# A change to a kernel

A Trainium2 kernel in raw Bass. Each change is traced through the code before it is run; then its result is given, and at the end why.

## The inputs

From the reference program:

~~~python
D_MODEL = 1024
BATCH = 1
SEQ = 1024
DEPTH = 1
DEC_BATCH = 8
DEC_SEQ = 8
PAST_LEN = 256
PAGE_SIZE = 128
CONV_WIDTH = D_MODEL // 2
SB_HEADS = 8
SB_HEAD_DIM = 64
SB_WIDTH = SB_HEADS * SB_HEAD_DIM
KSIZE = 3
D_FF = 2816
PLE_DIM = 256
Q_BLOCK = 128
EPS = 1e-6
SB_BIAS_INIT = -6.0
IN_SIZES = [CONV_WIDTH] * 3 + [SB_WIDTH] * 3 + [D_MODEL] * 2
N_IN = sum(IN_SIZES)
IN_SPLITS = np.cumsum(IN_SIZES)[:-1].tolist()
kernel_name = "gated_shortconv_stickbreaking_convffn_decode_step"
_drawn_inputs = setup_inputs
def setup_inputs(seed: int = 0) -> dict:
    key = jax.random.key(seed)
    ks = iter(jax.random.split(key, 40))
    f32 = jnp.float32
    n_pages = PAST_LEN // PAGE_SIZE
    n_used = DEC_BATCH * n_pages
    n_pool = n_used + n_used // 4
    def nrm(shape, scale=1.0):
        return jax.random.normal(next(ks), shape, f32) * scale
    def gain(shape):
        return 1.0 + 0.05 * jax.random.normal(next(ks), shape, f32)
    x_prompt = nrm((BATCH, SEQ, D_MODEL))
    x_sample = nrm((DEC_BATCH, DEC_SEQ, D_MODEL))
    cache_k = nrm((DEPTH, n_pool, PAGE_SIZE, SB_HEADS, SB_HEAD_DIM))
    cache_v = nrm((DEPTH, n_pool, PAGE_SIZE, SB_HEADS, SB_HEAD_DIM))
    state_conv = nrm((DEPTH, DEC_BATCH, KSIZE - 1, CONV_WIDTH))
    state_ffn_conv = nrm((DEPTH, DEC_BATCH, KSIZE - 1, 2 * D_FF))
    page_table = jax.random.permutation(next(ks), n_pool)[:n_used].reshape(DEC_BATCH, n_pages).astype(jnp.int32)
    p_prompt = nrm((DEPTH, BATCH, SEQ, PLE_DIM))
    p_sample = nrm((DEPTH, DEC_BATCH, DEC_SEQ, PLE_DIM))
    return {
        "x_prompt": x_prompt, "x_sample": x_sample,
        "cache_k": cache_k, "cache_v": cache_v,
        "state_conv": state_conv, "state_ffn_conv": state_ffn_conv,
        "page_table": page_table, "p_prompt": p_prompt, "p_sample": p_sample,
        "g_pre_mix": gain((DEPTH, D_MODEL)),
        "w_in": nrm((DEPTH, D_MODEL, N_IN), D_MODEL ** -0.5),
        "w_conv_a": nrm((DEPTH, KSIZE, CONV_WIDTH), KSIZE ** -0.5),
        "w_a": nrm((DEPTH, CONV_WIDTH, D_MODEL), CONV_WIDTH ** -0.5),
        "w_b": nrm((DEPTH, SB_WIDTH, D_MODEL), SB_WIDTH ** -0.5),
        "sb_bias": SB_BIAS_INIT + nrm((DEPTH, SB_HEADS), 0.1),
        "w_o": nrm((DEPTH, D_MODEL, D_MODEL), D_MODEL ** -0.5),
        "g_post_mix": gain((DEPTH, D_MODEL)),
        "g_pre_ffn": gain((DEPTH, D_MODEL)),
        "w_up": nrm((DEPTH, D_MODEL, 2 * D_FF), D_MODEL ** -0.5),
        "w_conv_f": nrm((DEPTH, KSIZE, 2 * D_FF), KSIZE ** -0.5),
        "b_conv_f": nrm((DEPTH, 2 * D_FF), 0.01),
        "w_down": nrm((DEPTH, D_FF, D_MODEL), D_FF ** -0.5),
        "g_post_ffn": gain((DEPTH, D_MODEL)),
        "w_ple": nrm((DEPTH, PLE_DIM, D_MODEL), PLE_DIM ** -0.5),
        "g_ple_gate": gain((DEPTH, D_MODEL)),
        "w_ple_gate": nrm((DEPTH, D_MODEL, D_MODEL), D_MODEL ** -0.5),
        "g_post_ple": gain((DEPTH, D_MODEL)),
    }
def setup_inputs(seed=0):
    import zlib
    import numpy as np
    out = dict(_drawn_inputs(seed))
    spreads = {}
    factors = {'sb_bias': 8.0, 'b_conv_f': 7.739, 'g_ple_gate': 5.719}
    for name, (base, spread) in spreads.items():
        noise = np.random.default_rng([zlib.crc32(name.encode()), seed]).standard_normal(out[name].shape)
        drawn = base * np.exp(spread * noise) if base else spread * noise
        out[name] = __import__('jax').numpy.asarray(drawn.astype(out[name].dtype))
    for name, factor in factors.items():
        out[name] = (out[name] * factor).astype(out[name].dtype)
    return out
~~~

## The kernel

This version passes the check below. Parts that the changes do not touch are left out, as marked.

~~~python
from contextlib import ExitStack, contextmanager
import concourse.bass as bass
from concourse import mybir
F32 = mybir.dt.float32
F32R = mybir.dt.float32r
I32 = mybir.dt.int32
ALU = mybir.AluOpType
ACT = mybir.ActivationFunctionType
ds = bass.ds
P = 128
D = 1024
KD = D // P
SEQ = 1024
NB, NT = 8, 8
NS = NB * NT
TOK = SEQ + NS
GROUPS = [(0, 384), (384, 384), (768, 320)]
NG = 3
BLK = SEQ // P
CW = 512
NC4 = CW // P
FF = 2816
NFF = FF // P
PLE = 256
# ... lines 25 to 35 stand in the diff
SLOTS = NSTEP + 3
IN_FILL = 21
PIECES = IN_FILL * KD // SLOTS
# ... lines 39 to 52 stand in the diff
    for units in ([3] * 40 + [6] * 8 + [3] * 8 + [(27, 3)] + [3] * 3 + [3, 3, 12, 12, 3, 3] * 10 + [12] * 2
# ... lines 54 to 63 left out
class Count:
    def __init__(self):
        self.base, self.turn = 0, None
    def at(self, d=0):
        v = self.base + d
        return v if self.turn is None else v + self.turn
    def step(self, k=1):
        self.base += k
        return self.at()
@contextmanager
def loop(eng, n, adds):
    with eng.Fori(0, n) as it:
        before = {c: c.base for c in adds}
        for c, per in adds.items():
            c.turn = it * per
        yield it
        for c, per in adds.items():
            assert c.base - before[c] == per, (list(adds.values()), [x.base - before[x] for x in adds])
            c.turn = None
    for c, per in adds.items():
        c.base = before[c] + n * per
def build(nc, inp, out, gate_spill):
    with ExitStack() as ctx:
        def sem(name):
            return ctx.enter_context(nc.semaphore(name))
        BASE = 16512
        TOP = 229368
        def at(name, shape, offset, dt=F32):
            size = 4
            for x in shape[1:]:
                size *= x
            assert BASE + offset + size <= TOP, (name, offset + size)
            return nc.alloc_sbuf_tensor_at(name, shape, dt, offset=BASE + offset)
# ... lines 97 to 99 left out
            def take(self, name, shape, dt=F32):
                size = 4
                for x in shape[1:]:
                    size *= x
                t = at(name, shape, self.p, dt)
                self.p += (size + 31) // 32 * 32
                assert self.p <= self.end, (name, self.p, self.end)
                return t
# ... lines 108 to 123 left out
        oT = at("oT", [P, NC4, TOK], R2 + NC4 * TOK * 4)
# ... lines 125 to 131 left out
        rs = a.take("rs", [P, TOK])
        ident = a.take("ident", [P, P])
        ones = a.take("ones", [P, P])
# ... lines 135 to 141 stand in the diff
        bias = a.take("bias", [P, 8])
        bias2 = a.take("bias2", [P, 8])
        qbd = a.take("qbd", [P, NB, 2, NT])
# ... lines 145 to 150 left out
        ms, rt = (a.take(n, [P, TOK]) for n in ("ms", "rt"))
        xn2s = a.take("xn2s", [NS, D])
        trif, compf = a.take("trif", [P, P]), a.take("compf", [P, P])
# ... lines 154 to 178 stand in the diff
        mb = [a.take(f"mb{i}", [P, 384]) for i in range(3)]
        a = Region(NORM, RTOP)
        ug, uv = a.take("ug", [P, UW]), a.take("uv", [P, UW])
        cg = a.take("cg", [P, TOK])
# ... lines 183 to 190 left out
        def f(t):
            return t.bitcast(F32)
        banks = [nc.alloc_psum_tensor(f"bank{i}", [P, 512], F32) for i in range(8)]
        ub = banks[0:3]
# ... lines 195 to 202 stand in the diff
        raw_in = [sem("raw_in0"), sem("raw_in1")]
        pk_in = [sem("pk_in0"), sem("pk_in1")]
        pv_in = sem("pv_in")
# ... lines 206 to 209 left out
        stg_out = [sem(f"stg_out{g}") for g in range(NG)]
# ... lines 211 to 223 left out
        a_m = sem("a_m")
# ... lines 225 to 230 stand in the diff
        a_nat = sem("a_nat")
        d_const = sem("d_const")
        d_lo = sem("d_lo")
        d_unit = sem("d_unit")
        d_r = sem("d_r")
# ... lines 236 to 241 stand in the diff
        d_x = sem("d_x")
# ... lines 243 to 249 left out
        p_m = sem("p_m")
        p_sum = sem("p_sum")
        p_s, p_tri, p_comp, p_av = (sem(n) for n in ("p_s", "p_tri", "p_comp", "p_av"))
# ... lines 253 to 279 left out
        IN_COLS = [(3 * CW, P), (4 * CW, P), (5 * CW, P), (CW, P), (2 * CW, P), (0, P),
                   (6 * CW, 2 * P), (6 * CW + P, 2 * P), (6 * CW + D, 2 * P), (6 * CW + D + P, 2 * P)]
        NIN = len(IN_COLS)
# ... lines 283 to 287 left out
        def part(t, g):
            o, w = GROUPS[g]
            return t[..., o:o + w]
# ... lines 291 to 300 left out
        def _(sp):
# ... lines 302 to 349 left out
            def keys(c, q):
                cached(c, q, lambda q, i: pk[:, q % 2, i, :], ck, pk_in[q % 2])
            def values(c, q):
                cached(c, q, lambda q, i: pv[:, 4 * q + i, :], cvv, pv_in)
# ... lines 354 to 474 left out
        def _(pool):
            me = Count()
            def then(ins):
                ins.then_inc(g_self, 1)
                pool.wait_ge(g_self, me.step())
            g = nc.gpsimd
            then(g.memset(ident[:, :], 0.0))
            g.affine_select(out=ident[:, :], in_=ident[:, :], compare_op=ALU.not_equal, fill=1.0, base=0,
                            pattern=[[-1, P]], channel_multiplier=1).then_inc(g_const, 1)
            then(g.memset(ones[:, :], 1.0))
            g.affine_select(out=trif[:, :], in_=ones[:, :], compare_op=ALU.is_ge, fill=0.0, base=0,
# ... lines 486 to 494 stand in the diff
                                 pattern=[[NT, NB], [0, 2], [1, NT]], channel_multiplier=-1))
            g.affine_select(out=new, in_=new, compare_op=ALU.is_ge, fill=FAR, base=0,
                            pattern=[[-NT, NB], [0, 2], [0, NT]], channel_multiplier=1)
            g.memset(qbd[:, :, :, :], 0.0).then_inc(g_const, 1)
# ... lines 499 to 607 left out
        def _(act):
            s_ = nc.scalar
            me = Count()
            job, unit, sqn, mis, rtn = Count(), Count(), Count(), Count(), Count()
# ... lines 612 to 614 left out
            def then(ins):
                ins.then_inc(a_self, 1)
                act.wait_ge(a_self, me.step())
            fld = Count()
# ... lines 619 to 623 left out
            def whi():
# ... lines 625 to 627 left out
                    act.wait_ge(p_unit, ends(job.base - 2))
# ... lines 629 to 636 stand in the diff
                else:
                    act.wait_ge(p_av, done)
                for i, (dst, src) in enumerate(ops(b)):
                    ins = s_.activation(dst, src, ACT.Copy)
                ins.then_inc(a_m, 1)
            def square(src, gr):
# ... lines 643 to 646 left out
                s_.activation(sq[k % 2][:, 0:GROUPS[gr][1]], src, ACT.Square).then_inc(a_sq, 1)
# ... lines 648 to 679 left out
            stn = [Count() for _ in range(NG)]
            for g in range(NG):
                act.sem_inc(stg_out[g], 16)
# ... lines 683 to 695 stand in the diff
                        dst = stg[g][:, :].rearrange("p (b n) -> p b n", n=P)
                    else:
                        dst = vn[:, 3 * g:3 * g + 3, :]
                    def ops(b):
                        b = b[:, 0:384].rearrange("p (b n) -> p b n", n=P)
# ... lines 701 to 707 stand in the diff
                    act.dma_start(o[:, 3 * g:3 * g + nb, ds(c * P, P)], dst[:, 0:nb, :]).then_inc(sm, 16)
                    if g == 2:
                        act.dma_start(os_[:, ds(c * P, P)], dst[0:NS, 2, :]).then_inc(sm, 16)
# ... lines 711 to 717 left out
                for n in range(SLOTS):
                    if n >= 1 and n - 1 < NSTEP:
                        s = n - 1
                        w = step_shape(s)[1]
                        act.wait_ge(d_sp, att.at(s + 1))
                        if s - 2 in COMPS:
# ... lines 724 to 730 stand in the diff
                        act.wait_ge(d_sub, att.at(s + 1))
                        if s >= 2:
                            act.wait_ge(p_av, att.at(s - 1))
# ... lines 734 to 743 stand in the diff
                        act.wait_ge(a_exp, att.at(n + 1))
                        s_.activation(t, t, ACT.Ln, bias=1.0).then_inc(a_ln, 1)
                    if FILL_AT.get(n, 1) % 3 == 0:
# ... lines 747 to 784 stand in the diff
            act.wait_ge(p_unit, ENDS[39])
            act.wait_ge(d_unit, ENDS[39])
            for src, dst in ((cout, ch), (oT, oh)):
                for k in range(NC4):
                    s_.activation(dst[:, k, :], src[:, k, :], ACT.Copy).then_inc(a_xhi, 1)
# ... lines 790 to 793 left out
            def merge(s):
                act.wait_ge(gat_in[s], gn[s].step(32))
                for h in range(2):
                    s_.activation(gat[2 * s + h][:, :], gat[2 * s + h][:, :], ACT.Sigmoid).then_inc(a_sig, 1)
# ... lines 798 to 838 left out
            def rows(pr):
# ... lines 840 to 954 left out
        def _(dve):
            v = nc.vector
            me = Count()
            job, unit, rtn, xhn, msn = Count(), Count(), Count(), Count(), Count()
            def then(ins):
                ins.then_inc(d_self, 1)
                dve.wait_ge(d_self, me.step())
# ... lines 962 to 965 left out
            def bank(gr):
                u = unit.base
                dve.wait_ge(p_unit, unit.step())
                return unit_bank(u)[:, 0:GROUPS[gr][1]]
# ... lines 970 to 997 left out
            for gr in range(NG):
                for k in range(KD):
                    b = bank(gr)
                    dve.wait_ge(a_sq, unit.at())
                    v.tensor_tensor(part(xl[:, k, :], gr), b, part(f(xh[:, k, :]), gr), ALU.subtract).then_inc(d_unit, 1)
# ... lines 1003 to 1009 stand in the diff
                views = [(lambda j: src[:, j:j + SEQ], dsts[0]),
                         (lambda j: src[:, US:UW].rearrange("p (b t) -> p b t", t=NT + 2)[:, :, j:j + NT], dsts[1])]
                for j in range(3):
                    for i, (xv, d) in enumerate(views):
# ... lines 1014 to 1017 left out
                        else:
                            ins = v.scalar_tensor_tensor(out=d, in0=xv(j), scalar=w[j], in1=d, op0=ALU.mult, op1=ALU.add)
                        if j == 2 and i == 1 and done is not None:
                            ins.then_inc(done, 1)
# ... lines 1022 to 1026 left out
            def pair(c):
                v.tensor_copy(bias2[:, 0:2], bias[:, ds(c * 2, 2)])
                then(v.tensor_scalar(bias2[:, 2:4], bias[:, ds(c * 2, 2)], 1 / SCALE, None, ALU.mult))
                mv = fars[:, :].rearrange("p (n h q) -> p n h q", h=2, q=NT)
# ... lines 1031 to 1055 stand in the diff
                    w = GROUPS[gr][1]
# ... lines 1057 to 1062 stand in the diff
                            ins = v.tensor_tensor(d, like(b[:, cols], d), like(part(rs[:, :], gr)[:, cols], d), ALU.mult)
                        ins.then_inc(d_unit, 1)
                    elif kind == 1:
                        scaled(tm1[:, 0:w], b, gr)
                        dve.wait_ge(d_unit, unit.at())
                        for d, cols in padded(uc, gr):
                            then(v.tensor_tensor(d, like(tm1[:, 0:w][:, cols], d), d, ALU.mult))
                        if gr == 2:
                            cc = cout[:, ds(c, 1), :].rearrange("p o t -> p (o t)")
                            wts = [cwt[:, 16 + j:17 + j] for j in range(3)]
                            dve.wait_ge(p_m, pm.at(0))
                            v.tensor_copy(so[:, 0:2], uc[:, SEQ:SEQ + 2])
                            v.tensor_copy(so[:, 2:18].rearrange("p (b t) -> p b t", t=2), us[:, :, NT:NT + 2]).then_inc(d_so, 1)
                            taps.append(conv(uc, split_cols(cc), wts, None, None))
                    elif kind == 2:
                        scaled(tm1[:, 0:w], b, gr)
                        dve.wait_ge(d_unit, unit.at())
                        cc = part(cout[:, ds(c, 1), :].rearrange("p o t -> p (o t)"), gr)
                        then(v.tensor_tensor(cc, cc, tm1[:, 0:w], ALU.mult))
                    else:
                        dve.wait_ge(stg_out[gr], stn[gr].at((16 if gr < 2 else 32) + 16 * (kind - 3)))
                        scaled(stg[gr][:, 0:w], b, gr)
                for n in range(SLOTS):
                    if n >= 1 and n - 1 < NSTEP:
# ... lines 1087 to 1112 stand in the diff
                            wlo()
# ... lines 1114 to 1119 left out
                for gr in range(NG):
                    stn[gr].step(80 if gr < 2 else 96)
            mis.base = pm.base = 2
# ... lines 1123 to 1129 stand in the diff
                for k in range(NC4):
                    dve.wait_ge(a_xhi, xhn.step())
                    v.tensor_tensor(lo[:, k, :], src[:, k, :], f(hi[:, k, :]), ALU.subtract).then_inc(d_xlo, 1)
            sg, mg = Count(), Count()
            def merge(m, s):
                dve.wait_ge(a_sig, sg.at(1))
                for gr in range(NG):
                    b = bank(gr)
                    v.tensor_tensor(ma[gr][:, 0:GROUPS[gr][1]], b, part(gat[2 * s][:, :], gr), ALU.mult).then_inc(d_unit, 1)
# ... lines 1139 to 1146 left out
                for gr in range(NG):
                    dve.wait_ge(a_xhi, xhn.step())
                    hi = part(bh[:, ds(m, 1), :].rearrange("p o t -> p (o t)"), gr)
                    lo = part(bl[:, ds(m, 1), :].rearrange("p o t -> p (o t)"), gr)
# ... lines 1151 to 1207 left out
            def into(u):
                for gr in range(NG):
                    b = bank(gr)
                    for d, cols in padded(u, gr):
                        ins = v.tensor_tensor(d, like(b[:, cols], d), like(part(rs[:, :], gr)[:, cols], d), ALU.mult)
# ... lines 1213 to 1329 left out
        def _(pe):
            t_ = nc.tensor
            job, unit, mis, att, cmp = Count(), Count(), Count(), Count(), Count()
# ... lines 1333 to 1374 left out
            def misc():
                pe.wait_ge(a_m, mis.at(-1))
                b = mb_[mis.base % 2]
                mis.step()
                return b
            pe.wait_ge(g_const, 2)
            def turned(b, src, rows=P):
                return t_.transpose(b, src, ident[0:rows, 0:rows])
# ... lines 1383 to 1390 left out
            for i in range(NG * KD + 2):
# ... lines 1392 to 1398 left out
                if i == KD:
                    pe.wait_ge(const_in, 16 * 7)
                    t_.transpose(mb_[0][:, 0:6 * KD], gnat[:, :], ident[0:6 * KD, 0:6 * KD]).then_inc(p_m, 1)
# ... lines 1402 to 1423 stand in the diff
                    ins.then_inc(p_m, 1)
# ... lines 1425 to 1431 left out
                    past(gr + 1)
# ... lines 1433 to 1475 stand in the diff
                        ins.then_inc(p_tri, 1)
# ... lines 1477 to 1499 stand in the diff
                    if k == 0:
# ... lines 1501 to 1505 left out
                    t_.matmul(b, h, xlo, start=False, stop=False, skip_group_check=True)
                    ins = t_.matmul(b, l, xhi, start=False, stop=(k == KD - 1), skip_group_check=True)
                    if k == KD - 1:
# ... lines 1509 to 1518 stand in the diff
                        piece(*divmod(q, KD))
                    if n < NG - 1:
                        new_rows(vT, 6, n + 1)
                    if n - 2 in COMPS:
# ... lines 1523 to 1533 stand in the diff
                for i, (hi, lo) in enumerate(((ch, cl), (oh, ol))):
                    if not first:
# ... lines 1536 to 1539 left out
                    for k in range(NC4):
                        h, l = tall(s, NC4 * i + k)
                        pe.wait_ge(d_xlo, NC4 * i + k + 1)
# ... lines 1543 to 1668 left out
            for gr in range(NG):
                for k in range(KD):
# ... lines 1671 to 1678 left out
                    for j, bl_ in enumerate(group_blocks(gr)):
                        w = block_rows(bl_)
# ... lines 1681 to 1687 stand in the diff
        "w_up", "w_conv_f", "b_conv_f", "w_down", "g_post_ffn", "w_ple", "g_ple_gate", "w_ple_gate", "g_post_ple"]
_OUTS = [("y_prompt", (1, SEQ, D)), ("y_sample", (NB, NT, D)),
         ("k_prompt", (1, 1, SEQ, 8, 64)), ("v_prompt", (1, 1, SEQ, 8, 64)),
# ... lines 1691 to 1709 left out
~~~

## The check

Each version is built for the chip and then run in the instruction-level simulator with its race detector on. The run must end, and the outputs must be finite and agree with the reference within bounds. A version can fail by a data race, a semaphore race, a deadlock, NaN or inf, wrong values, a read of memory that it has not written, or a refusal by the build. The simulator fills memory that was never written with NaN and refuses most reads of bytes that still belong to an earlier tile. The race detector takes semaphore waits and drains, with what follows from them, as order. Queue order serves between TensorE's matmuls and transposes, except in the row-tile case below; on another engine it does not order a compute instruction's write after an earlier compute instruction's read, whatever the distance. It also counts as data races, when nothing orders them, two engines on one PSUM bank and 32-partition quadrant, reads included; two matmuls from different row tiles of one tiling mode into one bank and quadrant; and two Pool instructions in which different Q7 cores both read or both write the same 16 partitions, the cores being counted from each operand's start partition. A wait on an engine's compute instruction covers its earlier compute instructions. Most reads of SBUF or PSUM bytes last written under another tensor's name are refused, padding included.

## Change 1, to the kernel above

~~~diff
--- before.py
+++ after.py
@@ -25,11 +25,12 @@
 PAGES = 2
 EPS = 1e-6
 SCALE = 64 ** -0.5
-FAR = -1.0e30 / SCALE
+BIG = 1.0e30
+FAR = -BIG / SCALE
 UW = SEQ + 2 + NB * (NT + 2)
 US = SEQ + 2
 GAINS = ["g_pre_mix", "g_post_mix", "g_pre_ffn", "g_post_ffn", "g_ple_gate", "g_post_ple"]
-STEPS = [(h, qh, kb) for h in range(2) for qh in range(2) for kb in range(4 * qh + 3, -1, -1)]
+STEPS = [(qh, kb, h) for qh in range(2) for kb in range(4 * qh + 3, -1, -1) for h in range(2)]
 NPS = len(STEPS)
 NSTEP = NPS + 1
 SAMPLE = NPS
@@ -39,14 +40,15 @@
 assert PIECES * SLOTS == IN_FILL * KD
 AHEAD = 1
 FILL_AT = {(KD * i + KD - 1) // PIECES: i for i in range(IN_FILL)}
-M_ITER = 18
+M_ITER = 16
 PM_ITER = 13
 def step_shape(s):
     if s == SAMPLE:
         return 0, 384, True, True, True
-    h, qh, kb = STEPS[s]
+    qh, kb, _ = STEPS[s]
     q0 = max(kb * P, qh * 512)
     return q0 - qh * 512, qh * 512 + 512 - q0, kb >= 4 * qh, kb == 4 * qh + 3, kb == 0
+LASTS = [s for s in range(NPS) if step_shape(s)[4] and s % 2]
 COMPS = [s for s in range(NSTEP) if not step_shape(s)[4]]
 def job_ends():
     n, ends = KD * NG, []
@@ -135,7 +137,7 @@
         tri = a.take("tri", [P, P], F32R)
         comp = a.take("comp", [P, P], F32R)
         full = a.take("full", [P, P], F32R)
-        far = a.take("far", [P, P])
+        farb = a.take("farb", [P, 2, P])
         fars = a.take("fars", [P, 384])
         bfars = a.take("bfars", [P, 384])
         gains = a.take("gains", [P, 6 * KD])
@@ -154,25 +156,29 @@
         gnat = a.take("gnat", [6 * KD, P])
         brow = a.take("brow", [1, 8])
         a = Region(R2 + ACTS, R3)
-        qT, kT, vT = (a.take(n, [P, TOK]) for n in ("qT", "kT", "vT"))
+        qh, kh = a.take("qh", [P, TOK], F32R), a.take("kh", [P, TOK], F32R)
+        qf, kf = at("qf", [P, TOK], a.p), at("kf", [P, TOK], a.p + TOK * 4)
+        ql, kl = a.take("ql", [P, TOK], F32R), a.take("kl", [P, TOK], F32R)
+        vT = a.take("vT", [P, TOK])
         pk = at("pk", [P, 2, 4, P], a.p - TOK * 4)
         vn = a.take("vn", [P, BLK + 1, P])
         pkT = a.take("pkT", [P, PAGES * NB * P])
         a2 = Region(R3T, RTOP)
         pv = a2.take("pv", [P, PAGES * NB, P])
-        uc = a2.take("uc", [P, UW])
-        tm1 = a.take("tm1", [P, 384])
+        uc = at("uc", [P, UW], a2.p)
         stg = [a2.take(f"stg{i}", [P, 384]) for i in range(NG)]
+        tm1 = a2.take("tm1", [P, 384])
         z = [a2.take(f"z{i}", [P, 512]) for i in range(3)]
-        tt = [a2.take(f"tt{i}", [P, 512]) for i in range(2)]
+        ll = [at(f"ll{i}", [P, 512], a2.p + i * 2048, F32R) for i in range(3)]
+        tt = [a2.take(f"tt{i}", [P, 512]) for i in range(3)]
         lh = [a2.take(f"lh{i}", [P, 512], F32R) for i in range(2)]
-        ll = [a2.take(f"ll{i}", [P, 512], F32R) for i in range(2)]
-        aa = [a.take(f"aa{i}", [P, 512]) for i in range(2)]
-        cwr = a.take("cwr", [2 * NB + 3, P])
-        so = a.take("so", [P, 18])
+        aa = [a2.take(f"aa{i}", [P, 512]) for i in range(2)]
+        cwr = a2.take("cwr", [2 * NB + 3, P])
+        so = a2.take("so", [P, 18])
         sot = a2.take("sot", [2 * NB, 2, P])
         cwt = a2.take("cwt", [P, 19])
-        pgt = a.take("pgt", [1, NB * PAGES], I32)
+        pgt = a2.take("pgt", [1, NB * PAGES], I32)
+        ks = a2.take("ks", [P, NS])
         a = Region(R3T, RTOP)
         gat = [a.take(f"gat{i}", [P, TOK]) for i in range(4)]
         ma = [a.take(f"ma{i}", [P, 384]) for i in range(3)]
@@ -195,8 +201,9 @@
         def unit_bank(u):
             return banks[(u - WIDE0) % 6] if WIDE0 <= u < WIDE1 else ub[u % 3]
         sb_ = banks[3:5]
-        pb_ = banks[5]
+        pb_ = banks[5:7]
         mb_ = banks[6:8]
+        ob_ = banks[7]
         x_in = [sem(f"x_in{g}") for g in range(NG)]
         const_in = sem("const_in")
         page_in = sem("page_in")
@@ -225,6 +232,7 @@
         a_abs, a_exp, a_ln, a_lhi, a_a = (sem(n) for n in ("a_abs", "a_exp", "a_ln", "a_lhi", "a_a"))
         a_rt = sem("a_rt")
         a_self = sem("a_self")
+        a_qk = sem("a_qk")
         a_xhi = sem("a_xhi")
         a_sig = sem("a_sig")
         a_gelu = sem("a_gelu")
@@ -236,6 +244,7 @@
         d_ms = sem("d_ms")
         d_self = sem("d_self")
         d_qbd = sem("d_qbd")
+        d_qk = sem("d_qk")
         d_z, d_sp, d_llo, d_sub = (sem(n) for n in ("d_z", "d_sp", "d_llo", "d_sub"))
         d_so = sem("d_so")
         d_t = sem("d_t")
@@ -486,9 +495,6 @@
                             pattern=[[-1, P]], channel_multiplier=1)
             g.affine_select(out=compf[:, :], in_=ones[:, :], compare_op=ALU.is_gt, fill=0.0, base=0,
                             pattern=[[1, P]], channel_multiplier=-1)
-            then(g.memset(far[:, :], 0.0))
-            g.affine_select(out=far[:, :], in_=far[:, :], compare_op=ALU.is_gt, fill=FAR, base=0,
-                            pattern=[[1, P]], channel_multiplier=-1)
             then(g.memset(fars[:, :], 0.0))
             new = fars[:, 0:P].rearrange("p (b h q) -> p b h q", b=NB, h=2)
             then(g.affine_select(out=new, in_=new, compare_op=ALU.is_gt, fill=FAR, base=0,
@@ -629,8 +635,8 @@
                 s_.activation(wh[s][:, :], raw[s][:, :], ACT.Copy).then_inc(a_hi, 1)
                 job.step()
             pmn = Count()
-            def evac(ops, done=None):
-                b = mb_[mis.base % 2]
+            def evac(ops, done=None, b=None):
+                b = mb_[mis.base % 2] if b is None else b
                 mis.step()
                 if done is None:
                     act.wait_ge(p_m, pmn.step())
@@ -683,13 +689,19 @@
                 stn[g].base = 16
             vno, soo, att = Count(), Count(), Count()
             def pair(c):
-                evac(lambda b: [(cwt[:, :], b[:, 0:19])])
+                def rounded(hi, src, u):
+                    for g in range(NG):
+                        act.wait_ge(d_unit, punit.at(u + g + 1))
+                        s_.activation(part(hi[:, :], g), part(src[:, :], g), ACT.Copy).then_inc(a_qk, 1)
+                evac(lambda b: [(cwt[:, :], b[:, 0:19])], b=ob_)
                 whi()
-                evac(lambda b: [(pkT[:, 0:512], b[:, :])])
+                evac(lambda b: [(pkT[:, 0:512], b[:, :])], b=ob_)
                 whi()
+                rounded(qh, qf, 0)
                 for q in range(1, 4):
-                    evac(lambda b: [(pkT[:, q * 512:(q + 1) * 512], b[:, :])])
+                    evac(lambda b: [(pkT[:, q * 512:(q + 1) * 512], b[:, :])], b=ob_)
                 whi()
+                rounded(kh, kf, 3)
                 def natural(kind, g):
                     if kind == 0:
                         act.wait_ge(stg_out[g], stn[g].at())
@@ -701,7 +713,7 @@
                         if g < 2:
                             return [(dst, b)]
                         return [(dst[:, 0:2, :], b[:, 0:2, :]), (dst[0:NS, 2, :], b[0:NS, 2, :])]
-                    evac(ops)
+                    evac(ops, b=ob_)
                     act.wait_ge(a_m, mis.at())
                     o, os_, sm = (kp_o, ks_o, stg_out[g]) if kind == 0 else (vp_o, vs_o, vn_out)
                     nb = 3 if g < 2 else 2
@@ -724,7 +736,7 @@
                             act.wait_ge(p_comp, cmp.at(COMPS.index(s - 2) + 1))
                         elif s >= 2:
                             act.wait_ge(p_tri, att.at(s - 1))
-                        s_.activation(lh[s % 2][:, 0:w], tt[s % 2][:, 0:w], ACT.Copy).then_inc(a_lhi, 1)
+                        s_.activation(lh[s % 2][:, 0:w], tt[s % 3][:, 0:w], ACT.Copy).then_inc(a_lhi, 1)
                     if n >= 2 and n - 2 < NSTEP:
                         s = n - 2
                         w = step_shape(s)[1]
@@ -734,10 +746,12 @@
                         s_.activation(aa[s % 2][:, 0:w], z[s % 3][:, 0:w], ACT.Exp).then_inc(a_a, 1)
                     if n < NSTEP:
                         act.wait_ge(d_z, att.at(n + 1))
-                        if n >= 2:
-                            act.wait_ge(d_llo, att.at(n - 1))
+                        if n - 3 in COMPS:
+                            act.wait_ge(p_comp, cmp.at(COMPS.index(n - 3) + 1))
+                        elif n >= 3:
+                            act.wait_ge(p_tri, att.at(n - 2))
                         w = step_shape(n)[1]
-                        t = tt[n % 2][:, 0:w]
+                        t = tt[n % 3][:, 0:w]
                         s_.activation(t, z[n % 3][:, 0:w], ACT.Abs).then_inc(a_abs, 1)
                         act.wait_ge(a_abs, att.at(n + 1))
                         s_.activation(t, t, ACT.Exp, scale=-1.0).then_inc(a_exp, 1)
@@ -747,38 +761,39 @@
                         whi()
                     if n < NG - 1:
                         natural(1, n + 1)
-                    if n >= 3 and step_shape(n - 3)[4]:
-                        s = n - 3
-                        if s == SAMPLE:
-                            def ops(b):
-                                src = b[:, 0:P].rearrange("p (b h q) -> p b h q", b=NB, h=2)
-                                r = []
-                                for h in range(2):
-                                    rows = slice(64 * h, 64 * h + 64)
-                                    r.append((oT[rows, ds(c, 1), SEQ:TOK].rearrange("p o (b q) -> p (o b) q", q=NT), src[rows, :, h, :]))
-                                return r
-                        else:
-                            h, qh, _ = STEPS[s]
-                            def ops(b, h=h, qh=qh):
+                    s = n - 3
+                    if s == SAMPLE:
+                        def ops(b):
+                            src = b[:, 0:P].rearrange("p (b h q) -> p b h q", b=NB, h=2)
+                            r = []
+                            for h in range(2):
                                 rows = slice(64 * h, 64 * h + 64)
-                                return [(oT[rows, ds(c, 1), qh * 512:qh * 512 + 512].rearrange("p o t -> p (o t)"), b[rows, :])]
-                        evac(ops, att.at(s + 1))
+                                r.append((oT[rows, ds(c, 1), SEQ:TOK].rearrange("p o (b q) -> p (o b) q", q=NT), src[rows, :, h, :]))
+                            return r
+                        evac(ops, att.at(s + 1), ob_)
+                    elif s in LASTS:
+                        qh_ = STEPS[s][0]
+                        evac(lambda b: [(oT[:, ds(c, 1), qh_ * 512:qh_ * 512 + 512].rearrange("p o t -> p (o t)"), b[:, :])],
+                             att.at(s + 1), ob_)
                 vno.step(64)
                 att.step(NSTEP)
                 cmp.step(len(COMPS))
                 fld.step(3 * NIN)
-                evac(lambda b: [(sot[0:2, 0, :], b[0:2, 0:P])])
+                punit.step(3 * NIN)
+                evac(lambda b: [(sot[0:2, 0, :], b[0:2, 0:P])], b=ob_)
                 act.wait_ge(a_m, mis.at())
                 act.dma_start(cp_o[:, ds(c * P, P)], sot[0:2, 0, :]).then_inc(so_out, 16)
-                evac(lambda b: [(sot[:, 1, :], b[0:2 * NB, 0:P])])
+                evac(lambda b: [(sot[:, 1, :], b[0:2 * NB, 0:P])], b=ob_)
                 act.wait_ge(a_m, mis.at())
                 act.dma_start(cs_o[:, ds(c * P, P)], sot[:, 1, :]).then_inc(so_out, 16)
                 soo.step(32)
                 act.wait_ge(vn_out, vno.at())
                 act.wait_ge(so_out, soo.at())
+            punit = Count()
+            punit.base = KD * NG
             cmp = Count()
             turn_jobs = (NIN, 3 * NIN)
-            with loop(act, NC4, {fld: 3 * NIN, job: NIN, mis: M_ITER, pmn: PM_ITER, att: NSTEP, cmp: len(COMPS), stn[0]: 80, stn[1]: 80,
+            with loop(act, NC4, {fld: 3 * NIN, punit: 3 * NIN, job: NIN, mis: M_ITER, pmn: PM_ITER, att: NSTEP, cmp: len(COMPS), stn[0]: 80, stn[1]: 80,
                                  stn[2]: 96, vno: 64, soo: 32}) as c:
                 pair(c)
             unit.base += 3 * NIN * NC4
@@ -1003,7 +1018,7 @@
             wlo()
             rstat(0)
             pm, mis, att, stn, son = Count(), Count(), Count(), [Count() for _ in range(NG)], Count()
-            cmp = Count()
+            qkn, qbn = Count(), Count()
             def scaled(dst, b, gr):
                 v.tensor_tensor(dst, b, part(rs[:, :], gr), ALU.mult).then_inc(d_unit, 1)
             def conv(src, dsts, w, bcol, done):
@@ -1031,25 +1046,37 @@
                 bv = bfars[:, :].rearrange("p (n h q) -> p n h q", h=2, q=NT)
                 for h in range(2):
                     then(v.tensor_scalar(bv[:, :, h, :], mv[:, :, h, :], bias2[:, 2 + h:3 + h], None, ALU.add))
+                for h in range(2):
+                    then(v.tensor_scalar(farb[:, h, :], f(comp[:, :]), -1.0, BIG, ALU.add, ALU.mult))
+                    then(v.tensor_scalar(farb[:, h, :], farb[:, h, :], bias2[:, h:h + 1], None, ALU.add))
                 wlo()
                 for gr in range(NG):
-                    scaled(part(qT[:, :], gr), bank(gr), gr)
+                    scaled(part(qf[:, :], gr), bank(gr), gr)
                 dve.wait_ge(d_unit, unit.at())
                 for h in range(2):
                     rows = slice(64 * h, 64 * h + 64)
-                    ins = v.tensor_copy(qbd[rows, :, h, :], qT[rows, SEQ:TOK].rearrange("p (b q) -> p b q", q=NT))
+                    ins = v.tensor_copy(qbd[rows, :, h, :], qf[rows, SEQ:TOK].rearrange("p (b q) -> p b q", q=NT))
                 ins.then_inc(d_qbd, 1)
                 wlo()
-                for gr in range(NG):
-                    scaled(part(kT[:, :], gr), bank(gr), gr)
+                def rest(lo, src, hi, gr, copied):
+                    dve.wait_ge(a_qk, qkn.step())
+                    if gr == NG - 1:
+                        dve.wait_ge(d_qbd, qbn.at(copied))
+                    v.tensor_tensor(part(lo[:, :], gr), part(src[:, :], gr), part(f(hi[:, :]), gr), ALU.subtract).then_inc(d_qk, 1)
+                for gr in range(NG):
+                    rest(ql, qf, qh, gr, 1)
+                for gr in range(NG):
+                    scaled(part(kf[:, :], gr), bank(gr), gr)
+                dve.wait_ge(d_unit, unit.at())
+                v.tensor_copy(ks[:, :], kf[:, SEQ:TOK]).then_inc(d_qbd, 1)
                 wlo()
                 dve.wait_ge(p_m, pm.at(5))
                 for gr in range(NG):
                     scaled(part(vT[:, :], gr), bank(gr), gr)
-                v.memset(uc[:, 0:2], 0.0)
+                    dve.wait_ge(p_m, pm.at(6 + gr))
+                    rest(kl, kf, kh, gr, 2)
+                qbn.step(2)
                 us = uc[:, US:UW].rearrange("p (b t) -> p b t", t=NT + 2)
-                dve.wait_ge(a_m, mis.at(1))
-                v.tensor_copy(us[:, :, 0:2], cwt[:, 0:16].rearrange("p (b t) -> p b t", t=2))
                 taps = []
                 def fill(i):
                     kind, gr = i // 3, i % 3
@@ -1057,6 +1084,12 @@
                     if kind == 2:
                         for _ in taps.pop() if taps else ():
                             pass
+                    if i == 0:
+                        for g in range(NG):
+                            dve.wait_ge(stg_out[g], stn[g].at(16 if g < 2 else 32))
+                        v.memset(uc[:, 0:2], 0.0)
+                        dve.wait_ge(a_m, mis.at(1))
+                        v.tensor_copy(us[:, :, 0:2], cwt[:, 0:16].rearrange("p (b t) -> p b t", t=2))
                     b = bank(gr)
                     if kind == 0:
                         for j, (d, cols) in enumerate(padded(uc, gr)):
@@ -1087,26 +1120,34 @@
                         s = n - 1
                         w = step_shape(s)[1]
                         dve.wait_ge(a_ln, att.at(s + 1))
-                        t = tt[s % 2][:, 0:w]
+                        t = tt[s % 3][:, 0:w]
                         v.scalar_tensor_tensor(out=t, in0=z[s % 3][:, 0:w], scalar=0.0, in1=t, op0=ALU.max, op1=ALU.add).then_inc(d_sp, 1)
                     if n >= 2 and n - 2 < NSTEP:
                         s = n - 2
                         o, w = step_shape(s)[:2]
                         dve.wait_ge(p_tri, att.at(s + 1))
-                        v.tensor_tensor(z[s % 3][:, 0:w], z[s % 3][:, 0:w], pb_[:, o:o + w], ALU.subtract).then_inc(d_sub, 1)
+                        v.tensor_tensor(z[s % 3][:, 0:w], z[s % 3][:, 0:w], pb_[s % 2][:, o:o + w], ALU.subtract).then_inc(d_sub, 1)
                     if n < NSTEP:
-                        w = step_shape(n)[1]
+                        _, w, dg, _, _ = step_shape(n)
                         dve.wait_ge(p_s, att.at(n + 1))
                         if n >= 3:
                             dve.wait_ge(a_a, att.at(n - 2))
-                        off = bias2[:, STEPS[n][0]:STEPS[n][0] + 1] if n < SAMPLE else 0.0
-                        v.tensor_scalar(z[n % 3][:, 0:w], sb_[n % 2][:, 0:w], SCALE, off, ALU.mult, ALU.add).then_inc(d_z, 1)
+                        zz, b = z[n % 3], sb_[n % 2]
+                        o = 0
+                        if n < SAMPLE and dg:
+                            o = P
+                            ins = v.scalar_tensor_tensor(out=zz[:, 0:P], in0=b[:, 0:P], scalar=SCALE, in1=farb[:, n % 2, :],
+                                                         op0=ALU.mult, op1=ALU.add)
+                        if o < w:
+                            off = bias2[:, n % 2:n % 2 + 1] if n < SAMPLE else 0.0
+                            ins = v.tensor_scalar(zz[:, o:w], b[:, o:w], SCALE, off, ALU.mult, ALU.add)
+                        ins.then_inc(d_z, 1)
                     i = FILL_AT.get(n)
                     if n >= 1 and n - 1 < NSTEP:
                         s = n - 1
                         w = step_shape(s)[1]
                         dve.wait_ge(a_lhi, att.at(s + 1))
-                        v.tensor_tensor(ll[s % 2][:, 0:w], tt[s % 2][:, 0:w], f(lh[s % 2][:, 0:w]), ALU.subtract).then_inc(d_llo, 1)
+                        v.tensor_tensor(ll[s % 3][:, 0:w], tt[s % 3][:, 0:w], f(lh[s % 2][:, 0:w]), ALU.subtract).then_inc(d_llo, 1)
                     if i is not None:
                         fill(i)
                         if i % 3 == 0:
@@ -1123,7 +1164,7 @@
             for g in range(NG):
                 stn[g].base = 16
             with loop(dve, NC4, {job: NIN, unit: 3 * NIN, mis: M_ITER, pm: PM_ITER, att: NSTEP, stn[0]: 80, stn[1]: 80,
-                                 stn[2]: 96, me: PAIR_SELF}) as c:
+                                 stn[2]: 96, qkn: 2 * NG, qbn: 2, me: PAIR_SELF}) as c:
                 pair(c)
             dve.wait_ge(d_self, me.at())
             for src, hi, lo in ((cout, ch, cl), (oT, oh, ol)):
@@ -1402,22 +1443,26 @@
                     t_.matmul(mb_[1][:, 0:8], ones[0:1, :], brow[:, :], start=True, stop=True).then_inc(p_m, 1)
                     mis.base = 2
             pe.wait_ge(d_const, 1)
-            cwn, pkn, pvn, son, qn = Count(), [Count(), Count()], Count(), Count(), Count()
+            cwn, pkn, pvn, son, qn, qkn = Count(), [Count(), Count()], Count(), Count(), Count(), Count()
             def pair():
                 u0 = unit.base
-                b = misc()
+                def once():
+                    pe.wait_ge(a_m, mis.at())
+                    mis.step()
+                    return ob_
+                b = once()
                 pe.wait_ge(cwr_in, cwn.step(32))
                 pe.sem_inc(pe_held, 1)
                 turned(b[:, 0:19], cwr[:, :], 19).then_inc(p_m, 1)
                 def past(q):
-                    b = misc()
+                    b = once()
                     pe.wait_ge(pk_in[q % 2], pkn[q % 2].step(64))
                     for i in range(4):
                         ins = turned(b[:, i * P:(i + 1) * P], pk[:, q % 2, i, :])
                     ins.then_inc(p_m, 1)
                 def new_rows(src, u, gr):
                     pe.wait_ge(d_unit, unit.at(u + gr + 1 - (unit.base - u0)))
-                    b = misc()
+                    b = once()
                     for j, bl_ in enumerate(group_blocks(gr)):
                         w = block_rows(bl_)
                         ins = turned(b[0:w, j * P:(j + 1) * P], src[:, bl_ * P:bl_ * P + w])
@@ -1433,43 +1478,49 @@
                 begin_job()
                 for gr in range(NG):
                     tile(gr, (job.base - 1) % 2, xh, xl)
-                    new_rows(kT, 3, gr)
+                    new_rows(kf, 3, gr)
                 new_rows(vT, 6, 0)
                 obank = {}
-                def scores(s):
-                    o, w, dg, first, last = step_shape(s)
-                    b = sb_[s % 2]
-                    if s >= 2:
-                        pe.wait_ge(d_z, att.at(s - 1))
-                    if s < SAMPLE:
-                        h, qh, kb = STEPS[s]
-                        rows = slice(64 * h, 64 * h + 64)
-                        q0 = qh * 512 + o
-                        ins = t_.matmul(b[:, 0:w], kT[rows, kb * P:(kb + 1) * P], qT[rows, q0:q0 + w], start=True, stop=True)
-                        if dg:
-                            ins = t_.matmul(b[:, 0:P], ident[:, :], far[:, :], start=False, stop=True, skip_group_check=True)
-                    else:
-                        pe.wait_ge(d_qbd, qn.step())
-                        flat = qbd[:, :, :, :].rearrange("p b h q -> p (b h q)")
-                        t_.matmul(b[:, 0:384], ident[:, :], bfars[:, :], start=True, stop=True, skip_group_check=True)
-                        t_.matmul(b[0:NS, 0:P], kT[:, SEQ:TOK], flat, start=False, stop=True, skip_group_check=True)
-                        for e in range(PAGES * NB):
-                            ins = t_.matmul(b[:, P + 16 * e:P + 16 * e + 16], pkT[:, e * P:(e + 1) * P],
-                                            flat[:, 16 * (e % NB):16 * (e % NB) + 16], start=False, stop=True, skip_group_check=True)
+                def scores(j):
+                    o, w, dg, first, last = step_shape(j)
+                    if j >= 2:
+                        pe.wait_ge(d_z, att.at(j))
+                    if j == 0:
+                        pe.wait_ge(d_qk, qkn.at(2 * NG - 1))
+                    elif first:
+                        pe.wait_ge(d_qk, qkn.at(2 * NG))
+                    qh_, kb, _ = STEPS[j]
+                    q0, keys = qh_ * 512 + o, slice(kb * P, (kb + 1) * P)
+                    for i, (k, q) in enumerate(((kh, qh), (kh, ql), (kl, qh))):
+                        for h in range(2):
+                            rows = slice(64 * h, 64 * h + 64)
+                            ins = t_.matmul(sb_[h][:, 0:w], k[rows, keys], q[rows, q0:q0 + w], start=(i == 0), stop=(i == 2))
+                            if i == 2:
+                                ins.then_inc(p_s, 1)
+                def sample_scores():
+                    b = sb_[SAMPLE % 2]
+                    pe.wait_ge(d_z, att.at(SAMPLE - 1))
+                    pe.wait_ge(d_qbd, qn.step(2))
+                    flat = qbd[:, :, :, :].rearrange("p b h q -> p (b h q)")
+                    t_.matmul(b[:, 0:384], ident[:, :], bfars[:, :], start=True, stop=True, skip_group_check=True)
+                    t_.matmul(b[0:NS, 0:P], ks[:, :], flat, start=False, stop=True, skip_group_check=True)
+                    for e in range(PAGES * NB):
+                        ins = t_.matmul(b[:, P + 16 * e:P + 16 * e + 16], pkT[:, e * P:(e + 1) * P],
+                                        flat[:, 16 * (e % NB):16 * (e % NB) + 16], start=False, stop=True, skip_group_check=True)
                     ins.then_inc(p_s, 1)
                 def both(out_, w_, s, a, b_, start):
                     t_.matmul(out_, w_[:, :], lh[s % 2][:, a:b_], start=start, stop=False, skip_group_check=True)
-                    return t_.matmul(out_, w_[:, :], ll[s % 2][:, a:b_], start=False, stop=True, skip_group_check=True)
+                    return t_.matmul(out_, w_[:, :], ll[s % 3][:, a:b_], start=False, stop=True, skip_group_check=True)
                 def within(s):
                     o, w, dg, first, last = step_shape(s)
                     pe.wait_ge(d_llo, att.at(s + 1))
-                    if first and s:
-                        pe.wait_ge(d_sub, att.at(s))
+                    if first and s >= 2:
+                        pe.wait_ge(d_sub, att.at(s - 1))
                     if s < SAMPLE:
-                        both(pb_[:, o:o + w], tri, s, 0, w, first).then_inc(p_tri, 1)
+                        both(pb_[s % 2][:, o:o + w], tri, s, 0, w, first).then_inc(p_tri, 1)
                     else:
                         for j in range(3):
-                            c = pb_[:, j * P:(j + 1) * P]
+                            c = pb_[s % 2][:, j * P:(j + 1) * P]
                             ins = both(c, tri, s, j * P, (j + 1) * P, j == 0)
                             for i in range(j):
                                 ins = both(c, full, s, i * P, (i + 1) * P, False)
@@ -1477,23 +1528,27 @@
                 def rest(s):
                     o, w, dg, first, last = step_shape(s)
                     pe.wait_ge(d_sub, att.at(s + 1))
-                    both(pb_[:, o:o + w], comp, s, 0, w, False).then_inc(p_comp, 1)
-                def values(s):
-                    o, w, dg, first, last = step_shape(s)
+                    both(pb_[s % 2][:, o:o + w], comp, s, 0, w, False).then_inc(p_comp, 1)
+                def values(j):
+                    o, w, dg, first, last = step_shape(j)
+                    if first:
+                        obank[0] = once()
+                    b, kb = obank[0], STEPS[j][1]
+                    for h in range(2):
+                        pe.wait_ge(a_a, att.at(j + h + 1))
+                        rows = slice(64 * h, 64 * h + 64)
+                        t_.matmul(b[rows, o:o + w], vn[:, kb, rows], aa[h][:, 0:w], start=first, stop=last,
+                                  skip_group_check=True).then_inc(p_av, 1)
+                def sample_values():
+                    s = SAMPLE
                     pe.wait_ge(a_a, att.at(s + 1))
-                    if first:
-                        obank[0] = misc()
-                    b = obank[0]
-                    if s < SAMPLE:
-                        kb = STEPS[s][2]
-                        ins = t_.matmul(b[:, o:o + w], vn[:, kb, :], aa[s % 2][:, 0:w], start=first, stop=last, skip_group_check=True)
-                    else:
-                        pe.wait_ge(pv_in, pvn.step(256))
-                        t_.matmul(b[:, 0:P], vn[0:NS, BLK, :], aa[s % 2][0:NS, 0:P], start=True, stop=False, skip_group_check=True)
-                        for e in range(PAGES * NB):
-                            c = 16 * (e % NB)
-                            ins = t_.matmul(b[:, c:c + 16], pv[:, e, :], aa[s % 2][:, P + 16 * e:P + 16 * e + 16],
-                                            start=False, stop=(e == PAGES * NB - 1), skip_group_check=True)
+                    b = once()
+                    pe.wait_ge(pv_in, pvn.step(256))
+                    t_.matmul(b[:, 0:P], vn[0:NS, BLK, :], aa[s % 2][0:NS, 0:P], start=True, stop=False, skip_group_check=True)
+                    for e in range(PAGES * NB):
+                        c = 16 * (e % NB)
+                        ins = t_.matmul(b[:, c:c + 16], pv[:, e, :], aa[s % 2][:, P + 16 * e:P + 16 * e + 16],
+                                        start=False, stop=(e == PAGES * NB - 1), skip_group_check=True)
                     ins.then_inc(p_av, 1)
                 def piece(i, k):
                     gr, s = i % 3, (job.base - (0 if i % 3 == 0 and k == 0 else 1)) % 2
@@ -1509,10 +1564,14 @@
                         ins.then_inc(p_unit, 1)
                 fbank = [None]
                 for n in range(SLOTS):
-                    if n < NSTEP:
+                    if n == SAMPLE:
+                        sample_scores()
+                    elif n < NPS and n % 2 == 0:
                         scores(n)
-                    if n >= 3:
-                        values(n - 3)
+                    if n - 3 == SAMPLE:
+                        sample_values()
+                    elif n >= 4 and n % 2 == 0 and n - 4 < NPS:
+                        values(n - 4)
                     for q in range(PIECES * n, PIECES * (n + 1)):
                         if q == PIECES * n + AHEAD and 0 <= n - 2 < NSTEP:
                             within(n - 2)
@@ -1523,11 +1582,12 @@
                         rest(n - 2)
                 att.step(NSTEP)
                 cmp.step(len(COMPS))
+                qkn.step(2 * NG)
                 pe.wait_ge(d_so, son.step())
-                turned(misc()[0:2, 0:P], so[:, 0:2]).then_inc(p_m, 1)
-                turned(misc()[0:2 * NB, 0:P], so[:, 2:18]).then_inc(p_m, 1)
+                turned(once()[0:2, 0:P], so[:, 0:2]).then_inc(p_m, 1)
+                turned(once()[0:2 * NB, 0:P], so[:, 2:18]).then_inc(p_m, 1)
             with loop(pe, NC4, {job: NIN, unit: 3 * NIN, mis: M_ITER, att: NSTEP, cmp: len(COMPS), cwn: 32,
-                                pkn[0]: 128, pkn[1]: 128, pvn: 256, son: 1, qn: 1}):
+                                pkn[0]: 128, pkn[1]: 128, pvn: 256, son: 1, qn: 2, qkn: 2 * NG}):
                 pair()
             def branches(s, first=False):
                 begin_job()
@@ -1681,7 +1741,7 @@
                         ins = turned(b[0:w, j * P:(j + 1) * P], y[:, k, bl_ * P:bl_ * P + w])
                     ins.then_inc(p_unit, 1)
             assert job.base == NJOBS, job.base
-PAIR_SELF = 13
+PAIR_SELF = 17
 FFN_SELF = 10
 _INS = ["x_prompt", "x_sample", "cache_k", "cache_v", "state_conv", "state_ffn_conv", "page_table", "p_prompt",
         "p_sample", "g_pre_mix", "w_in", "w_conv_a", "w_a", "w_b", "sb_bias", "w_o", "g_post_mix", "g_pre_ffn",
~~~

### Trace

1. Hunks in order.
 - Constants: BIG; STEPS becomes (qh, kb, h); M_ITER 18→16; LASTS.
 - SBUF: `far` becomes `farb`. `qT`/`kT` split into `qh,kh,ql,kl`; `qf`/`kf` lie under `ql`/`kl`; `uc` lies under `stg`; `ll` lies under `tt` (three each). tm1, aa, cwr, so, pgt move to a2; `ks` is new.
 - PSUM: `pb_` = banks 5, 6; `ob_` = bank 7. Semaphores a_qk, d_qk.
 - Pool: the `far` fill goes.
 - ACT: every pair evacuation uses `ob_`; `rounded`; new tt wait; oT copied whole.
 - DVE: farb, `rest`, ks, fill 0 waits, masked z. PE: `once`, paired scores and values, `sample_*`. PAIR_SELF 17.

2. Counts. NPS = 2·(4+8) = 24, SAMPLE = 24, SLOTS = 28. Lasts are steps 6, 7, 22, 23 and 24, so COMPS has 21 entries; LASTS = [7, 23]. ACT evacuations: 1 + 4 + 3 + 3 + 2 + 1 + 2 = 16. PE `once` calls: cwr 1, past 4, kf 3, vT 3, `first` at j=0 and 8, sample 1, so 2 = 16. p_m gets 13. DVE `then` gains 2·2, so 13+4 = 17. a_qk and d_qk give 6 a pair, d_qbd 2, and these match the loop dictionaries.

3. Does bank 6 clash, being both `pb_[1]` and `mb_[0]`? Inside the pair every `evac` has `ob_`. The first `once` waits a_m ≥ 2, so both preamble evacuations are over. After the loop `misc` starts from an even base; bank 6's last reader, sub(23), precedes a_a(24), which `sample_values` awaited. Bank 6 has one user at a time.

4. Can the single bank 7 deadlock the start of a pair? ACT runs evac cwt, evac pkT0, `rounded(qh)`, three evacs, `rounded(kh)`, natural. If past(1..3) sat inside the q job, past(2) would wait on an evac behind `rounded(qh)`, which needs all q units. The lines just before `past(gr + 1)` are left out, but that call stands directly ahead of the v job's `begin_job()`, so it closes the k job's loop. The q tiles are then already issued, and DVE scales q before asking for a_qk. past(2) gets its evac. In the v job, new_rows(kf,1) needs natural(0,0), which follows `rounded(kh)`; that needs only scaled k. No circle here.

5. In-place q and k. ACT's reads of qf are covered by `dve.wait_ge(a_qk, qkn.step())`. The qbd copy reads qf[SEQ:TOK], in group 2 only, guarded by d_qbd ≥ 1; the ks copy is guarded by ≥ 2. PE transposes kf under that name; p_m after cwr and four pasts is 5, and group gr gives 6+gr, exactly `pm.at(6 + gr)` before kl is written. Nothing reads qf or kf afterwards until rewritten. Next pair's scaled qf follows its p_unit, and PE's increment covers the earlier scores.

6. Scores, j=0: kb=3, keys 384..512 are group 1, queries 0..512. d_qk ≥ 5 means ql0-2, kl0, kl1, and DVE had awaited a_qk for kh0, kh1. j=8 waits 6. Row tile 0 writes only bank 3, row tile 64 only bank 4, so the PSUM page's warning on two row tiles in one bank is not met. j=2 waits d_z ≥ 2, both z done; p_s gives j+1 for h=0 and j+2 for h=1. The sample at 24 uses bank 3 and waits d_z ≥ 23, z(22) read.

7. Mask. comp is 1 where column > partition. (comp−1)·BIG gives 0 there and −1e30 elsewhere, equal to FAR·SCALE; bias is added after. At step 0 w = 128, so only the first instruction runs; at step 2 w = 256 and both run, the increment being on the second. DVE rewrites farb next pair only after later waits covered z(23). exp(−1e30) is 0, so no NaN arises.

8. Prefix bank. s=8 is first on bank 5: waits d_sub ≥ 7, sub(6) done. s=9 waits ≥ 8, sub(7). s=2: rest(0) was issued in slot 2 after d_sub ≥ 1, and within(2) comes in slot 4 on the same queue. start=True clears the bank's bits, and later wider steps overwrite untouched columns and add elsewhere, as the PSUM page states.

9. tt/ll ring. Abs(n) writes tt[n%3], whose bytes PE reads as ll of step n−3: wait p_comp for n−3 or p_tri ≥ n−2. n=3: p_comp ≥ 1, rest(0) in PE slot 2. n=9: step 6 is not in COMPS, so p_tri ≥ 7. n=24: step 21 in COMPS. ACT's lh copy precedes ll by a_lhi. At n=0 of the next pair d_z follows PE's new scores, behind all old reads.

10. Values. n=4: j=0 needs a_a(0), a_a(1), produced in ACT slots 2 and 3. a_a(s), s=4, slot 6, waits p_av ≥ 3: values(2) runs at PE slot 6's head, needing ACT slots 4 and 5. n=10: values(6), p_av 8, ACT evac(7) in slot 10; values(8) at slot 12 finds it. n=26: values(22); a_a(24) waits 23; evac(23) waits 24; n=27 sample. Halves 0:64 and 64:128 lie in different quadrants, so each start flag clears only its own, and K is 128 for both.

11. uc over stg: uc is 4424 bytes, stg 4608. Fill 0 waits stg_out ≥ 32, 32, 48, that is the k-row DMAs of this pair, issued before ACT's slots. Does a stg write at fill 9 overtake DVE's own conv reads of uc? Fill 6 exhausts taps first, then `dve.wait_ge(d_unit, unit.at())` on a later DVE instruction covers them. Every uc column is rewritten as uc: 0:2, pads, padded groups.

12. Space. Region a: 5·4352 + 4608 + 8192 = 34560, before 32160. a2: 36864, before 36800. The limits R3 and RTOP are left out. pgt and cwr now sit in a2; their loads and what the preamble keeps there are also left out, so no fault can be asserted.

13. Removed pool fill: `then(g.memset(fars...))` still waits behind compf, and g_const counts keep their two increments. Names: ACT's `qh_` avoids the tensor `qh`; punit is defined before the call; DVE's dropped cmp has no printed use.

14. Nothing printed fails. The riskiest access is the write of kl over kf while PE transposes kf, closed by `dve.wait_ge(p_m, pm.at(6 + gr))`. What remains is unseen space and the early loads of pgt and cwr. The forecast is a pass.

Verdict before the run: it passes the check (chance of passing: 77 in 100).

### Result

The version passed the check. It also gave the right result on a Trainium2 chip.

## Why change 1 passed

A near version failed with a data race:

~~~text
RaceCondition: Single-core race (core 0)
WRITE(ql_104) without proper synchronization with prior op READ(qf_102) which is DVE instruction #53, but this WRITE is only synchronized with DVE instructions through #52.
Prior Instruction I-4394 : DVE TensorCopy wait:S[d_unit]>=R[DVE_tmp_4389] out=[dt.float32@qbd_86_set:[[128, 64], [16, 8], [1, 8]]] in=[dt.float32@qf_102_set+1024:[[1088, 64], [1, 64]]] 
Current Instruction I-4413 : DVE TensorTensor wait:S[a_qk]>=R[DVE_tmp_4410] out=[dt.float32r@ql_104_set+768:[[1088, 128], [1, 320]]] in=[dt.float32@qf_102_set+768:[[1088, 128], [1, 320]], dt.float32@qh_100_set+768:[[1088, 128], [1, 320]]] op=AluOpType.subtract  update:S[d_qk]++1
~~~

From that version to this one:

~~~diff
--- before.py
+++ after.py
@@ -1019,5 +1019,5 @@
             rstat(0)
             pm, mis, att, stn, son = Count(), Count(), Count(), [Count() for _ in range(NG)], Count()
-            qkn = Count()
+            qkn, qbn = Count(), Count()
             def scaled(dst, b, gr):
                 v.tensor_tensor(dst, b, part(rs[:, :], gr), ALU.mult).then_inc(d_unit, 1)
@@ -1059,9 +1059,11 @@
                 ins.then_inc(d_qbd, 1)
                 wlo()
-                def rest(lo, src, hi, gr):
+                def rest(lo, src, hi, gr, copied):
                     dve.wait_ge(a_qk, qkn.step())
+                    if gr == NG - 1:
+                        dve.wait_ge(d_qbd, qbn.at(copied))
                     v.tensor_tensor(part(lo[:, :], gr), part(src[:, :], gr), part(f(hi[:, :]), gr), ALU.subtract).then_inc(d_qk, 1)
                 for gr in range(NG):
-                    rest(ql, qf, qh, gr)
+                    rest(ql, qf, qh, gr, 1)
                 for gr in range(NG):
                     scaled(part(kf[:, :], gr), bank(gr), gr)
@@ -1073,5 +1075,6 @@
                     scaled(part(vT[:, :], gr), bank(gr), gr)
                     dve.wait_ge(p_m, pm.at(6 + gr))
-                    rest(kl, kf, kh, gr)
+                    rest(kl, kf, kh, gr, 2)
+                qbn.step(2)
                 us = uc[:, US:UW].rearrange("p (b t) -> p b t", t=NT + 2)
                 taps = []
@@ -1162,5 +1165,5 @@
                 stn[g].base = 16
             with loop(dve, NC4, {job: NIN, unit: 3 * NIN, mis: M_ITER, pm: PM_ITER, att: NSTEP, stn[0]: 80, stn[1]: 80,
-                                 stn[2]: 96, qkn: 2 * NG, me: PAIR_SELF}) as c:
+                                 stn[2]: 96, qkn: 2 * NG, qbn: 2, me: PAIR_SELF}) as c:
                 pair(c)
             dve.wait_ge(d_self, me.at())
~~~

The change lays `qf`/`kf` on the bytes of `ql`/`kl`, so each residual subtraction overwrites its own source. For `ql` group 2, columns 768 to 1087, three other instructions read those bytes: ACT's rounding copy and DVE's two `tensor_copy` instructions, one per head, of `qf[rows, SEQ:TOK]` into `qbd`. The wait on `a_qk` covers ACT and, through ACT's `d_unit` wait, the scaling of group 2. It does not cover the `qbd` copies, issued after that scaling. The near version had only this wait; its message names the first copy as DVE #53, against a `ql` write ordered through #52 only.

This version adds `dve.wait_ge(d_qbd, qbn.at(copied))` for the last group. The increment sits on the second copy, and a wait on an engine's compute instruction covers its earlier compute instructions. Value 2 does the same for the `ks` copy of `kf`; `qbn.step(2)` and `qbn: 2` keep the count across pairs. PE's transposes of `kf` are closed by `pm.at(6 + gr)`.

The deciding rule, that DVE queue order does not order a write after an earlier read, comes from the check's text and the message. The VectorE page says an operation starts once the pipeline has emptied, but adds that one which is not held starts earlier, and it calls this no visibility fence. The near version on a chip: not run.

The trace in hindsight. Step 5 decided it: it put the `qbd` copy behind d_qbd ≥ 1 and the `ks` copy behind ≥ 2, the guard that the near version lacks. Step 2 is false at "so COMPS has 21 entries": 25 steps less the five lasts 6, 7, 22, 23, 24 leaves 20. Nothing rests on it, as the code uses `len(COMPS)`. Step 6 is false at "queries 0..512" for j=0: there o is 384 and w is 128, so the queries are 384..512; the range 0..512 is that of all the `qh` = 0 steps, and the wait it checks covers either. Step 14 ranked the `kf` transposes as riskiest; the near run failed at the `qf` copy instead. Step 4 placed `past(gr + 1)` in the k job's loop although the lines just before that call are left out, and step 12 left the region limits and the early loads of `pgt` and `cwr` open. The pass settles those doubts for this build, and the chip run gave the right result.

To carry over. When a result is made to overwrite its own source in place, list every reader of those bytes, same-engine DVE copies included, and find for each a semaphore wait or an explicit drain that reaches that reader itself and not merely the instruction before it.
